# A change to a kernel

A Trainium2 kernel in Tile. Each change is traced through the code before it is run; then its result is given, and at the end why.

## The inputs

From the reference program:

~~~python
D_MODEL = 1024
BATCH = 1
SEQ = 1024
DEPTH = 1
GRID_W = 64
CTX_LEN = 256
HEAD_DIM = 64
ROPE_THETA = 10000.0
NORM_EPS = 1e-6
F32 = jnp.float32
A_HEADS = 4
A_QK = HEAD_DIM
A_V = 2 * HEAD_DIM
A_QBLOCK = 128
B_HEADS = 4
B_DK = HEAD_DIM // 2
B_DV = HEAD_DIM
B_GATE_RANK = 16
B_GATE_TAU = 16.0
B_CHUNK = 64
C_HEADS = 4
C_DH = HEAD_DIM
NA_ROWS = 8
NA_COLS = 16
A_WIDTH = A_HEADS * A_V
B_WIDTH = B_HEADS * B_DV
C_WIDTH = C_HEADS * C_DH
MIX_WIDTH = A_WIDTH + B_WIDTH + C_WIDTH
IN_SIZES = (A_HEADS * 2 * A_QK, A_HEADS * 2 * A_QK, A_WIDTH,
            B_HEADS * B_DK, B_HEADS * B_DK, B_WIDTH, B_WIDTH, 2 * B_GATE_RANK,
            C_WIDTH, C_WIDTH, C_WIDTH)
IN_WIDTH = sum(IN_SIZES)
N_GROUPS = 4
EXPERTS_PER_GROUP = 8
N_EXPERTS = N_GROUPS * EXPERTS_PER_GROUP
TOP_K = 2
EXPERT_HIDDEN = 512
MOE_BLOCK = 128
kernel_name = 'hybrid_prefix_diffusion_trunk'
_drawn_inputs = setup_inputs
def setup_inputs(seed: int = 0) -> dict:
    key = jax.random.key(seed)
    ks = jax.random.split(key, 23)
    D = D_MODEL
    def nrm(k, shape, s):
        return jax.random.normal(k, shape, F32) * s
    return {
        'x': nrm(ks[0], (BATCH, SEQ, D), 1.0),
        'c': nrm(ks[1], (BATCH, D), 1.0),
        'ctx': nrm(ks[2], (BATCH, CTX_LEN, D), 1.0),
        'c_ctx': nrm(ks[3], (D,), 1.0),
        'w_mod': nrm(ks[4], (DEPTH, D, 6 * D), 0.5 * D ** -0.5),
        'b_mod': nrm(ks[5], (DEPTH, 6 * D), 0.02),
        'norm1_g': 1.0 + nrm(ks[6], (DEPTH, D), 0.02),
        'norm2_g': 1.0 + nrm(ks[7], (DEPTH, D), 0.02),
        'w_in': nrm(ks[8], (DEPTH, D, IN_WIDTH), D ** -0.5),
        'w_out': nrm(ks[9], (DEPTH, MIX_WIDTH, D), MIX_WIDTH ** -0.5),
        'diff_lambda': nrm(ks[10], (DEPTH, 4, A_QK), 0.1),
        'diff_sub_g': 1.0 + nrm(ks[11], (DEPTH, A_V), 0.02),
        'gla_w_decay': nrm(ks[12], (DEPTH, 2, B_GATE_RANK, B_HEADS * B_DK), B_GATE_RANK ** -0.5),
        'gla_b_decay': nrm(ks[13], (DEPTH, 2, B_HEADS * B_DK), 0.1),
        'gla_norm_g': 1.0 + nrm(ks[14], (DEPTH, B_DV), 0.02),
        'na_rel_bias': nrm(ks[15], (DEPTH, C_HEADS, 2 * NA_ROWS - 1, 2 * NA_COLS - 1), 0.02),
        'w_router_group': nrm(ks[16], (DEPTH, D, N_GROUPS), D ** -0.5),
        'b_router_group': nrm(ks[17], (DEPTH, N_GROUPS), 0.01),
        'w_router_expert': nrm(ks[18], (DEPTH, D, N_EXPERTS), D ** -0.5),
        'b_router_expert': nrm(ks[19], (DEPTH, N_EXPERTS), 0.01),
        'w_expert_up': nrm(ks[20], (DEPTH, N_EXPERTS, D, 2 * EXPERT_HIDDEN), D ** -0.5),
        'w_expert_down': nrm(ks[21], (DEPTH, N_EXPERTS, EXPERT_HIDDEN, D), EXPERT_HIDDEN ** -0.5),
        'final_g': 1.0 + nrm(ks[22], (D,), 0.02),
    }
def setup_inputs(seed=0):
    import zlib
    import numpy as np
    out = dict(_drawn_inputs(seed))
    spreads = {}
    factors = {'norm1_g': 8.0,
     'norm2_g': 4.216,
     'diff_lambda': 3.938,
     'diff_sub_g': 29.65,
     'gla_w_decay': 2.784,
     'gla_b_decay': 7.327,
     'gla_norm_g': 8.0,
     'na_rel_bias': 184.585,
     'b_router_group': 21.416,
     'b_router_expert': 21.74,
     'final_g': 24.428}
    for name, (base, spread) in spreads.items():
        noise = np.random.default_rng([zlib.crc32(name.encode()), seed]).standard_normal(out[name].shape)
        drawn = base * np.exp(spread * noise) if base else spread * noise
        out[name] = jnp.asarray(drawn.astype(out[name].dtype))
    for name, factor in factors.items():
        out[name] = (out[name] * factor).astype(out[name].dtype)
    return out
~~~

## The kernel

This version passes the check below. Parts that the changes do not touch are left out, as marked.

~~~python
import numpy as np
from contextlib import ExitStack
import concourse.bass as bass
import concourse.tile as tile
from concourse import mybir
from concourse.bass import ds
F32 = mybir.dt.float32
F32R = mybir.dt.float32r
I32 = mybir.dt.int32
U32 = mybir.dt.uint32
AF = mybir.ActivationFunctionType
OP = mybir.AluOpType
AX = mybir.AxisListType
PSUM = bass.MemoryType.PSUM
DRAM = bass.MemoryType.DRAM
D = 1024
T = 1024
L = 256
TL = T + L
NT = 8
NTL = 10
EPS = 1e-6
E = 32
H = 512
CAP = 128
NOV = 16
TCH = [(0, 512), (512, 512), (1024, 256)]
# ... lines 28 to 30 left out
def body(nc, tc, d, tap=None, upto=None):
# ... lines 32 to 36 left out
    def dmab(t, src):
        nc.sync.dma_start(t, src)
    G = ctx.enter_context(tc.tile_pool(name="G", bufs=1))
# ... lines 40 to 50 left out
    ident = G.tile([128, 128], F32, name="ident")
# ... lines 52 to 55 left out
        for _ in range(3):
# ... lines 57 to 64 left out
    def run(g):
        for _ in g:
            pass
# ... lines 68 to 71 left out
    QB, KB, GB, VBc, RBc, QN, KN, VNc, QA, KA, VAc = OFFS
    MbS = tc.tile_pool(name="Mb", bufs=1, side="right")
    rbm = MbS.__enter__().tile([128, NT, 256], F32, name="rbm")
    mixB = rbm.rearrange("p t (j q) -> p t j q", j=2)
# ... lines 76 to 80 left out
    hp = HP.enter_context(tc.tile_pool(name="hp", bufs=1))
    hh = hp.tile([128, 8, TL], F32R, name="hh")
    hl = hp.tile([128, 8, TL], F32R, name="hl")
    wp = HP.enter_context(tc.tile_pool(name="wp", bufs=2))
    w_in = d["w_in"].rearrange("(k p) f -> p k f", p=128)
    def load_w(c0):
        wh = wp.tile([128, 8, 256], F32R, name="wh")
        wl = wp.tile([128, 8, 256], F32R, name="wl")
        for z in range(2):
            s = slice(4 * z, 4 * z + 4)
            raw = wp.tile([128, 4, 256], F32, name="raw")
            dmab(raw, w_in[:, s, c0:c0 + 256])
            nc.scalar.copy(wh[:, s], raw)
            nc.vector.tensor_sub(wl[:, s], raw, wh[:, s].bitcast(F32))
        return wh, wl
    cact = G.tile([128, 8, 2], F32, name="cact")
    one1 = G.tile([128, 1], F32, name="one1")
# ... lines 98 to 101 left out
    m3 = P1.enter_context(tc.tile_pool(name="m3", bufs=2, side="right"))
    pj1 = P1.enter_context(tc.tile_pool(name="pj1", bufs=5, space=PSUM))
    ps1 = P1.enter_context(tc.tile_pool(name="ps1", bufs=2, space=PSUM))
# ... lines 105 to 114 left out
    nc.vector.tensor_mul(cact, cc, ce)
    xn = m1.tile([128, NTL, D], F32, name="xn")
# ... lines 117 to 121 left out
    def load_x(t0, t1):
        for t in range(t0, t1):
            dmab(xn[:, t, :], d["x"][t * 128:(t + 1) * 128, :] if t < NT else d["ctx"][(t - NT) * 128:(t - NT + 1) * 128, :])
    def load_mod(i):
        for u in range(4):
# ... lines 127 to 148 stand in the diff
            for m in range(2):
                for j in range(2):
                    c = 4 * s + 2 * m + j
                    nc.tensor.matmul(pm[:, c:c + 1], lhsT=a[s][:, m, 128 * j:128 * j + 128], rhs=one1, start=True,
                                     stop=True, skip_group_check=True)
        k0 = slice(2 * i, 2 * i + 2)
        for s in range(2):
            nc.vector.tensor_add(mS[:, s, k0], pm[:, 4 * s:4 * s + 2], bm0[:, 0, k0])
            nc.vector.scalar_tensor_tensor(aS[:, s, k0], pm[:, 4 * s + 2:4 * s + 4], 1.0, bm0[:, 1, k0], op0=OP.add,
                                           op1=OP.add)
            nc.vector.tensor_mul(aS[:, s, k0], aS[:, s, k0], g1T[:, k0])
    def x_norm(t0, nt):
        for t in range(t0, t0 + nt):
            junk = m3.tile([128, 512], F32, name="h32", bufs=3)
            s2_ = m3.tile([128, 2], F32, name="s2_", bufs=4)
            for z in range(2):
                nc.scalar.activation(junk, xn[:, t, 512 * z:512 * z + 512], AF.Square, accum_out=s2_[:, z:z + 1])
            nc.vector.tensor_add(ss[:, t:t + 1], s2_[:, 0:1], s2_[:, 1:2])
        v_ = ss[:, t0:t0 + nt]
        nc.vector.tensor_scalar(v_, v_, 1.0 / D, EPS, op0=OP.mult, op1=OP.add)
        rsqrt(v_, rt[:, 0, t0:t0 + nt], rt[:, 1, t0:t0 + nt])
        for t in range(t0, t0 + nt):
            nc.vector.tensor_scalar(xn[:, t, :], xn[:, t, :], rt[:, 0, t:t + 1], None, op0=OP.mult)
    QKP = [(0, 0), (128, 0), (0, 1), (128, 1), (128, 2)]
    pq = {x: pj1.tile([128, 512], F32, name="pj") for x in QKP}
    def h_make(k, ci):
        t0, n = TCH[ci]
        s = 1 if ci == 2 else 0
        pt = ps1.tile([128, 512], F32, name="pt")
        for u in range(n // 128):
# ... lines 179 to 185 stand in the diff
        for c in (0, 128):
            if (c, ci) not in pq:
                continue
            ps = pq[c, ci]
            a, b = wh0[:, k, c:c + 128], wl0[:, k, c:c + 128]
            x, y = hh[:, k, t0:t0 + n], hl[:, k, t0:t0 + n]
            nc.tensor.matmul(ps[:, :n], lhsT=a, rhs=x, start=(k == 0), stop=False)
            nc.tensor.matmul(ps[:, :n], lhsT=a, rhs=y, start=False, stop=False)
# ... lines 194 to 216 stand in the diff
        if c == 0:
            nc.scalar.activation(qbT[:, t0:t0 + n], ps[:, :n], AF.Copy, scale=32.0 ** -0.5)
        else:
            nc.scalar.copy(kbT[:, t0:t0 + n], ps[:, :n])
    P1.__exit__(None, None, None)
    BI = ExitStack()
    bi = BI.enter_context(tc.tile_pool(name="bi", bufs=1, side="right"))
    vb = bi.tile([128, NTL, 256], F32, name="vb")
    cum = [bi.tile([128, TL], F32, name=f"cum{z}") for z in range(2)]
    S8 = [bi.tile([128, NT, 64], F32, name=f"S8{z}") for z in range(2)]
# ... lines 227 to 232 left out
    wq = SW.enter_context(tc.tile_pool(name="wq", bufs=1))
    st = {}
    def proj_t(wh, wl, c, t0, n):
        ps = pj.tile([128, 512], F32, name="pj")
        for k in range(8):
            a, b = wh[:, k, c:c + 128], wl[:, k, c:c + 128]
            x, y = hh[:, k, t0:t0 + n], hl[:, k, t0:t0 + n]
# ... lines 240 to 245 stand in the diff
        for k in range(8):
            a, b = hh[:, k, t * 128:(t + 1) * 128], hl[:, k, t * 128:(t + 1) * 128]
# ... lines 248 to 258 stand in the diff
        wl = wq.tile([128, 8, 288], F32R, name="wl")
        dmab(raw, w_in[:, :, GB:GB + 288])
        for z in range(4):
            s = slice(2 * z, 2 * z + 2)
            nc.scalar.copy(wh[:, s], raw[:, s])
            nc.vector.tensor_sub(wl[:, s], raw[:, s], wh[:, s].bitcast(F32))
# ... lines 265 to 288 stand in the diff
                                             ps.rearrange("p (r b c) -> p b r c", b=4, r=8), AF.Copy, scale=0.125)
                    else:
                        nc.scalar.copy(e32[:, :n], ps[:, :n])
                    ehi = st["p"].tile([128, 512], F32R, name="ehi")
                    elo = st["p"].tile([128, 512], F32R, name="elo")
                    nc.scalar.copy(ehi[:, :n], e32[:, :n])
                    nc.vector.tensor_sub(elo[:, :n], e32[:, :n], ehi[:, :n].bitcast(F32))
# ... lines 296 to 308 stand in the diff
                    for x, y, op in ((pa, pb, OP.subtract), (pb, pa, OP.add)):
                        t1 = st["p"].tile([128, 512], F32, name="t1")
                        t2 = st["p"].tile([128, 512], F32, name="t2")
                        nc.vector.tensor_mul(t1, x, C_)
                        nc.vector.tensor_mul(t2, y, S_)
                        nc.gpsimd.tensor_tensor(t1, t1, t2, op=op)
                        rs.append(t1)
                else:
                    rs = [st["p"].tile([128, 512], F32, name=f"t{i + 1}") for i in range(2)]
                    nc.scalar.copy(rs[0][:, :n], pa[:, :n])
                    nc.scalar.copy(rs[1][:, :n], pb[:, :n])
                for z, r in enumerate(rs):
# ... lines 321 to 326 left out
                    else:
                        nc.scalar.copy(ehi[:, :n], r[:, :n])
                        nc.vector.tensor_sub(elo[:, :n], r[:, :n], ehi[:, :n].bitcast(F32))
# ... lines 330 to 336 stand in the diff
        ST.__exit__(None, None, None)
        ST2 = ST.enter_context(ExitStack())
        rp = ST2.enter_context(tc.tile_pool(name="rp", bufs=1))
# ... lines 340 to 343 left out
        st["p"] = ST2.enter_context(tc.tile_pool(name="st3", bufs=2))
    def chain():
# ... lines 346 to 348 left out
        w, job, before = nxt, job_rb, None
        for c0, job_n, before_n in jobs + [(None, None, None)]:
# ... lines 351 to 353 left out
            for i, cost in enumerate(job(*w)):
                if i == 0 and job_n:
                    w_n = load_vg() if c0 is None else load_w(c0)
                yield cost
            w, job, before = w_n, job_n, before_n
        yield from last_steps()
    main = chain()
    def take(us):
        got = 0.0
        while got < us - 0.01:
            c = next(main, None)
            if c is None:
# ... lines 366 to 368 left out
    def merge(*gens):
        done = [0.0] * len(gens)
        live = set(range(len(gens)))
        while live:
            i = min(live, key=lambda k: done[k])
            try:
                done[i] += next(gens[i][0]) / gens[i][1]
            except StopIteration:
                live.discard(i)
    run(take(8 * 2.6))
    run(take(10 * 2.9))
    SW.__exit__(None, None, None)
    st["p"] = ST.enter_context(tc.tile_pool(name="st2", bufs=2))
    SM = ExitStack()
    mm = SM.enter_context(tc.tile_pool(name="mm", bufs=1))
    PB = ExitStack()
    pb = PB.enter_context(tc.tile_pool(name="pb", bufs=1, space=PSUM))
    def gen_m():
# ... lines 387 to 394 stand in the diff
                    dmab(wm, wmv[:, k:k + 2, 2 * D + 512 * q:2 * D + 512 * q + 512])
                    if k == 0:
                        nc.vector.tensor_scalar(a[0], wm[:, 0], cact[:, k, 0:1], None, op0=OP.mult)
                    else:
                        nc.vector.scalar_tensor_tensor(a[0], wm[:, 0], cact[:, k, 0:1], a[0], op0=OP.mult, op1=OP.add)
                elif k == 1:
                    nc.scalar.activation(a[1], wm[:, 1], AF.Copy, scale=cact[:, k, 0:1])
                elif k == 3:
                    nc.vector.scalar_tensor_tensor(a[0], wm[:, 1], cact[:, k, 0:1], a[0], op0=OP.mult, op1=OP.add)
                else:
                    pr = mm.tile([128, 512], F32, name="pr")
                    nc.scalar.activation(pr, wm[:, 1], AF.Copy, scale=cact[:, k, 0:1])
# ... lines 407 to 418 stand in the diff
        nc.scalar.copy(rows, pt[:32, :128])
        nc.sync.dma_start(MR.rearrange("a b (c q) -> (a b c) q", q=128), rows)
        yield 1
    SC = 1.0 / 16.0
    def gen_s():
        S1 = ExitStack()
        bs = S1.enter_context(tc.tile_pool(name="bs", bufs=1, side="right"))
        wdec = bs.tile([32, 2, 128], F32, name="wdec")
        dmab(wdec, d["wdec"])
        bdec = bs.tile([128, 2], F32, name="bdec")
        dmab(bdec, d["bdecT"])
        gbT = bs.tile([32, TL], F32, name="gbT")
        for t0, n in TCH:
            pt = pb.tile([128, 512], F32, name="pl", bufs=2)
# ... lines 433 to 439 stand in the diff
            for t0, n in TCH:
                ps = pb.tile([128, 512], F32, name="pl", bufs=2)
                nc.tensor.matmul(ps[:, :n], lhsT=wdec[:, z, :], rhs=gbT[:, t0:t0 + n], start=True, stop=True)
                nc.scalar.activation(za[:, t0:t0 + n], ps[:, :n], AF.Identity, bias=bdec[:, z:z + 1])
# ... lines 444 to 447 left out
            rst = bs.tile([128, TL], F32, name="zn")
# ... lines 449 to 458 left out
        bs = S2.enter_context(tc.tile_pool(name="bt", bufs=2, side="right"))
        grow = bs.tile([128, 256], F32, name="grow", bufs=1)
        dmab(grow, bass.AP(tensor=d["gla_g"].tensor, offset=d["gla_g"].offset, ap=[[0, 128], [0, 4], [1, 64]]))
        oF = bs.tile([128, NT * 256], F32, name="oF", bufs=1)
        rF = rbm.rearrange("p t f -> p (t f)")
        def gate_part(z):
            s = slice(512 * z, 512 * z + 512)
            nc.scalar.activation(oF[:, s], rF[:, s], AF.Exp, scale=-1.0)
            nc.vector.tensor_scalar(oF[:, s], oF[:, s], 1.0, None, op0=OP.add)
            nc.vector.reciprocal(oF[:, s], oF[:, s])
            nc.gpsimd.tensor_mul(rF[:, s], rF[:, s], oF[:, s])
            nc.gpsimd.tensor_mul(rbm[:, 2 * z:2 * z + 2], rbm[:, 2 * z:2 * z + 2], grow[:, None, :].to_broadcast([128, 2, 256]))
        tot, dec, prev = [], [], [None, None]
        for z in range(2):
            cv = cum[z].rearrange("p (c u i) -> p c u i", u=2, i=64)
            end = 63 if z == 0 else 0
            t_ = bs.tile([128, NTL, 1], F32, name=f"tot{z}", bufs=1)
            nc.vector.tensor_add(t_, cv[:, :, 0, end:end + 1], cv[:, :, 1, end:end + 1])
            e_ = bs.tile([128, NTL, 1], F32, name=f"dec{z}", bufs=1)
            nc.scalar.activation(e_, t_, AF.Exp, scale=SC)
            tot.append(t_)
# ... lines 480 to 488 stand in the diff
            end = 63 if z == 0 else 0
            ek = bs.tile([128, 4, 2, 64], F32, name="ek")
            nc.vector.tensor_tensor(ek[:, :m, far, :], cv[:, :, far, end:end + 1].to_broadcast([128, m, 64]),
                                    cv[:, :, far, :], op=OP.subtract)
            nc.vector.tensor_tensor(ek[:, :m, near, :], tot[z][:, c0:c1].to_broadcast([128, m, 64]), cv[:, :, near, :],
                                    op=OP.subtract)
# ... lines 495 to 524 stand in the diff
    def gen_l():
        BL = ExitStack()
        bl = BL.enter_context(tc.tile_pool(name="bl", bufs=2, side="right"))
        lmask = bl.tile([128, 5, 32], I32, name="lmask", bufs=1)
        dmab(lmask, d["lmask"])
        hmask = bl.tile([128, 256], F32, name="hmask", bufs=1)
        dmab(hmask, d["hmask"])
        qbd = []
        for i in range(2):
            q_ = bl.tile([128, 4, N], F32, name=f"qbd{i}", bufs=1)
# ... lines 535 to 537 left out
        state = {}
        def prep(g, lv, hm, n_):
            cols = slice(g * N, (g + 1) * N)
            Q = qbd[n_ % 2]
            K = kbT[:, cols]
            if hm:
                n = N // (2 * hm)
                f = Fc[:, cols].rearrange("p (n u i) -> p n u i", u=2, i=hm)
                b = Bc[:, cols].rearrange("p (n u i) -> p n u i", u=2, i=hm)
                eqt = bl.tile([128, N], F32, name="eqt")
                ev = eqt.rearrange("p (n u i) -> p n u i", u=2, i=hm)
                fm = f[:, :, 0, hm - 1:hm].to_broadcast([128, n, hm])
                bm = b[:, :, 1, 0:1].to_broadcast([128, n, hm])
                if hm == 64:
# ... lines 552 to 557 left out
                if hm > 1:
                    ekt = bl.tile([128, N], F32, name="ekt")
                    kv = ekt.rearrange("p (n u i) -> p n u i", u=2, i=hm)
# ... lines 561 to 570 left out
                    p = slice(32 * h, 32 * h + 32)
                    nc.scalar.activation(Q[p, h, :], qbT[p, cols], AF.Copy, scale=2.0)
            return K, Q
        def products(g, lv, hm, K, Q):
            if lv == 0:
                state["AT"] = bl.tile([128, GT, 4, 128], F32, name="AT", bufs=1)
                state["AD"] = bl.tile([128, GT, 4, 32], F32, name="AD", bufs=1)
            AT = state["AT"]
            ADf = state["AD"].rearrange("p c h t -> p (c h) t")
            if hm <= 32:
                x_ = 1 if hm == 32 else 0
                pl = pb.tile([128, 512], F32, name="pl", bufs=2)[:, :GT * 128].rearrange("p (a b) -> p a b", b=32)
                for c in range(GT):
                    for j in range(4):
                        s0, t0 = c * 128 + 32 * j, c * 128 + 32 * (j ^ x_)
                        nc.tensor.matmul(pl[32 * j:32 * j + 32, 4 * c:4 * c + 4, :], lhsT=K[:, s0:s0 + 32],
                                         rhs=Q[:, :, t0:t0 + 32], start=(c == 0), stop=(c == GT - 1),
                                         skip_group_check=True)
                if hm == 0:
                    nc.scalar.copy(ADf, pl)
                elif hm < 32:
                    nc.vector.copy_predicated(ADf, lmask[:, lv - 1, None, :].to_broadcast([128, GT * 4, 32]), pl)
                else:
                    for j in range(4):
                        p = slice(32 * j, 32 * j + 32)
                        ATj = AT[p].rearrange("p c h t -> p (c h) t")
                        nc.scalar.copy(ATj[:, :, 32 * (j ^ 1):32 * (j ^ 1) + 32], pl[p])
                        nc.gpsimd.tensor_copy(ATj[:, :, 32 * j:32 * j + 32], ADf[p])
            else:
                pl = pb.tile([128, 512], F32, name="pl", bufs=2).rearrange("p (a b) -> p a b", b=64)
                for c in range(GT):
                    for u in range(2):
                        s0, t0 = c * 128 + 64 * u, c * 128 + 64 * (1 - u)
                        nc.tensor.matmul(pl[64 * u:64 * u + 64, 4 * c:4 * c + 4, :], lhsT=K[:, s0:s0 + 64],
                                         rhs=Q[:, :, t0:t0 + 64], start=(c == 0), stop=(c == GT - 1),
                                         skip_group_check=True)
                for u in range(2):
                    p = slice(64 * u, 64 * u + 64)
                    ATu = AT[p].rearrange("p c h t -> p (c h) t")
                    nc.scalar.copy(ATu[:, :, 64 * (1 - u):64 * (1 - u) + 64], pl[p])
        def queries(g):
            qx = []
            for z in range(2):
                cv = cum[z].rearrange("p (c u i) -> p c u i", u=2, i=64)[:, GT * g:GT * g + GT]
                near, far = (0, 1) if z == 0 else (1, 0)
                end = 63 if z == 0 else 0
                eq = bl.tile([128, GT, 2, 64], F32, name=f"eq{z}")
                nc.vector.tensor_tensor(eq[:, :, far, :], cv[:, :, far, :],
                                        cv[:, :, near, end:end + 1].to_broadcast([128, GT, 64]), op=OP.add)
# ... lines 620 to 625 left out
        def out(g, qx):
            AT = state["AT"]
            oB = bl.tile([128, GT, 256], F32, name="oB")
            for c in range(GT):
                cg = g * GT + c
                sb = []
                for z in range(2):
                    s_ = bl.tile([128, 4, 64], F32, name=f"sb{z}", bufs=1)
# ... lines 634 to 639 stand in the diff
                    nc.tensor.matmul(po[:, 64 * h:64 * h + 64], lhsT=AT[:, c, h, :], rhs=vb[:, cg, 64 * h:64 * h + 64],
                                     start=(h == 0), stop=False, skip_group_check=True)
# ... lines 642 to 648 stand in the diff
            sq = bl.tile([128, GT, 256], F32, name="sq", bufs=1)
            nc.gpsimd.tensor_mul(sq, oB, oB)
            sB = bl.tile([128, GT * 4], F32, name="sB")
            nc.vector.tensor_reduce(sB, sq.rearrange("p c (h v) -> p (c h) v", v=64), axis=AX.X, op=OP.add)
            nc.vector.tensor_scalar(sB, sB, 1.0 / 64, EPS, op0=OP.mult, op1=OP.add)
            rB = bl.tile([128, 2, GT * 4], F32, name="rB")
# ... lines 655 to 669 stand in the diff
                yield from g_
        levels = [(g, lv, hm) for g in range(NT // GT) for lv, hm in enumerate((0, 1, 2, 4, 8, 16, 32, 64))]
        pend = prep(*levels[0], 0)
        tail = iter(())
        for n_, (g, lv, hm) in enumerate(levels):
            nxt_ = prep(*levels[n_ + 1], n_ + 1) if n_ + 1 < len(levels) else None
            yield 1
            if hm == 32:
                qx = queries(g)
            products(g, lv, hm, *pend)
            pend = nxt_
            yield 1
            next(tail, None)
# ... lines 683 to 692 stand in the diff
    def gen_c():
        vc = c2.tile([128, 2, 256], F32, name="vc", bufs=1)
        dmab(vc, VN[T:TL].rearrange("(t p) f -> p t f", p=128))
        units = [(hp_, w, j) for hp_ in range(2) for w in range(8) for j in range(2)]
# ... lines 697 to 709 left out
        def load_win(hp_, w):
            rb_, cb_, r0, c0 = geo(w)
# ... lines 712 to 724 left out
        def scores(u):
            hp_, w, j = u
            kk, master = heads[hp_]
            rb_, cb_, r0, c0 = geo(w)
# ... lines 729 to 738 left out
            for z in range(2):
                q = cq[:, z, j, :]
                first = z == 0
# ... lines 742 to 755 left out
        def trans(u, s):
            pt = pc.tile([128, 640], F32, name="cps")
            for i in range(5):
                nc.tensor.transpose(pt[:, i * 128:(i + 1) * 128], s[:, i * 128:(i + 1) * 128], ident)
            pT = c2.tile([128, 640], F32, name="cpT")
            nc.scalar.copy(pT, pt)
            pend[u] = pT
        def values(hp_, w):
            rb_, cb_, r0, c0 = geo(w)
            vw = win[hp_, w][2]
            po = pc.tile([128, 128], F32, name="cpo", bufs=1)
            for i in range(5):
                for j in range(2):
                    h = 2 * hp_ + j
                    vv = vc[:, i, 64 * h:64 * h + 64] if i < 2 else vw[:, i - 2, 64 * h:64 * h + 64]
                    nc.tensor.matmul(po[64 * j:64 * j + 64, :], lhsT=vv, rhs=pend[hp_, w, j][:, i * 128:(i + 1) * 128],
# ... lines 772 to 812 stand in the diff
            nc.scalar.copy(mh, mix)
            nc.vector.tensor_sub(ml, mix, mh.bitcast(F32))
            for n in range(2):
                cs = slice(512 * n, 512 * n + 512)
                ps = pj.tile([128, 512], F32, name="pj")
                for k in range(2):
                    nc.tensor.matmul(ps, lhsT=mh[:, k, :], rhs=hi[:, k, cs], start=(k == 0), stop=False)
# ... lines 820 to 826 stand in the diff
    qtl = {}
    def load_q(t, g):
        q = qtl[t, g] = late["aq"].tile([128, 2, 4, 128], F32R, name="aq")
# ... lines 830 to 832 left out
                dmab(q[64 * half:64 * half + 64, z].bitcast(F32), src)
    def last_steps():
# ... lines 835 to 841 stand in the diff
                        xp.tile([128, E], I32, name="gidx"), xp.tile([128, NOV], I32, name="sido"),
                        xp.tile([128, NOV], I32, name="gido"), xp.tile([1, NOV], I32, name="bexp"),
                        xp.tile([1, 1], I32, name="novt"), xp.tile([128, NT, 36], F32, name="lg"),
                        xp.tile([128, E], F32, name="run"), xp.tile([128, E], F32, name="acc"))
        ap_ = A.enter_context(tc.tile_pool(name="ap", bufs=1))
        late["aq"] = A.enter_context(tc.tile_pool(name="aq", bufs=2))
# ... lines 848 to 860 stand in the diff
                dmab(kk[i].bitcast(F32), KS.rearrange("z i q t -> (z i) q t")[:, i, :])
            dmab(va[:, :, 128 * h:128 * h + 128], vsrc[:, :, 128 * h:128 * h + 128])
        load_q(0, 1)
        yield from g
    W_S1, W_S2 = 72.0, 52.0
    merge((take(W_S1), W_S1), (gen_m(), 41.0), (gen_s(), 44.0))
    SM.__exit__(None, None, None)
    S0.__exit__(None, None, None)
    merge((take(W_S2), W_S2), (gen_l(), 105.0))
# ... lines 870 to 872 left out
    McS = tc.tile_pool(name="Mc", bufs=1, side="right")
    mixC = McS.__enter__().tile([128, 2, T], F32, name="mixC")
# ... lines 875 to 884 stand in the diff
    MbS.__exit__(None, None, None)
    PJ.__exit__(None, None, None)
    xp, x1, kk, va = late["xp"], late["x1"], late["kk"], late["va"]
    iot, gate, gmx, eid, rk, sidx, gidx, sido, gido, bexp, novt, lg, run_, acc = late["tabs"]
# ... lines 889 to 896 left out
    w2 = O2.enter_context(tc.tile_pool(name="w2", bufs=2, side="right"))
# ... lines 898 to 901 left out
    dmab(lamv, bass.AP(tensor=dl.tensor, offset=dl.offset, ap=[[0, 128], [64, 4], [1, 64]]))
# ... lines 903 to 964 left out
    def a_trans(u, c0, nn):
        if c0 == 0:
            u.eT = a2.tile([128, TL], F32, name="eT")
        pt = apt()
# ... lines 969 to 973 left out
        u.po = po
# ... lines 975 to 984 left out
    class Til:
# ... lines 986 to 989 left out
        def small(self, name, shape, bufs=2):
# ... lines 991 to 1003 left out
        def mixt(self):
            pt = apt()
# ... lines 1006 to 1044 left out
        def ht(self, g):
            if g == 0:
                self.hT = w2.tile([128, 8, 128], F32, name="hT", bufs=1)
            pt = apt()
# ... lines 1049 to 1111 left out
    units = [Unit(t, h) for t in range(NT) for h in range(4)]
# ... lines 1113 to 1115 left out
    PA, PB = 8, 1
# ... lines 1117 to 1127 left out
    with tc.manual_schedule(engines={ET.PE, ET.DVE, ET.Activation}):
        for i in range(NU + 1):
# ... lines 1130 to 1187 left out
            if 1 <= i <= 4:
                wout_part(i - 1, 128 * (i - 1), wah, wal, w2.tile([128, D], F32, name="h2"), m2b)
# ... lines 1190 to 1246 left out
    def overflow_tables():
# ... lines 1248 to 1282 left out
        bs = e1.tile([1, NOV], F32, name="bs")
        V.tensor_reduce(bs, be, axis=AX.X, op=OP.add)
# ... lines 1285 to 1306 left out
        for n_ in range(2 * NT):
# ... lines 1308 to 1318 left out
    rw = Ex.enter_context(tc.tile_pool(name="rw", bufs=10))
    sp = Ex.enter_context(tc.tile_pool(name="sp", bufs=5))
    e1 = Ex.enter_context(tc.tile_pool(name="e1", bufs=1))
# ... lines 1322 to 1329 left out
    def split(raw):
        hi = sp.tile([128, D], F32R, name="whi")
        lo = sp.tile([128, D], F32R, name="wlo")
# ... lines 1333 to 1335 left out
    def e_gather(gi_, xg):
# ... lines 1337 to 1341 left out
        for g in range(2):
            pt = pe.tile([128, 4, 128], F32, name="ept")
# ... lines 1344 to 1350 left out
    def e_load(src, n):
        out = []
        for kk in range(n):
            raw = rw.tile([128, 2, D], F32, name="wraw")
# ... lines 1355 to 1357 left out
    def e_mm(ps, raws, ah, al):
        nk = 2 * len(raws)
        for k in range(nk):
            hi, lo = split(raws[k // 2][:, k % 2, :])
# ... lines 1362 to 1374 left out
    def e_down(raws, sg, si_):
        pt = pe.tile([128, 4, 128], F32, name="ept")
# ... lines 1377 to 1382 left out
        py = pd.tile([128, D], F32, name="epy")
# ... lines 1384 to 1423 left out
        for n_, t_ in (("gate", gate), ("sidx", sidx), ("gidx", gidx), ("sido", sido), ("gido", gido), ("novt", novt), ("bexp", bexp)):
# ... lines 1425 to 1456 left out
def _columns():
# ... lines 1458 to 1467 left out
    parts = [("QB", o["qb"] + r(128)), ("KB", o["kb"] + r(128)), ("GB", o["gb"] + r(32)), ("VB", o["vb"] + r(256)),
# ... lines 1469 to 1471 left out
    for _, c in parts:
# ... lines 1473 to 1475 left out
PERM, OFFS = _columns()
def _constants():
# ... lines 1478 to 1487 left out
    for hm in (1, 2, 4, 8, 16):
# ... lines 1489 to 1493 left out
    for w in range(8):
        rb, cb = divmod(w, 4)
        r0, c0 = 4 * rb, (0, 8, 24, 32)[cb]
# ... lines 1497 to 1555 left out
~~~

## The check

Each version is built for the chip and then run in the instruction-level simulator with its race detector on. The run must end, and the outputs must be finite and agree with the reference within bounds. A version can fail by a data race, a semaphore race, a deadlock, NaN or inf, wrong values, a read of memory that it has not written, or a refusal by the build. The simulator fills memory that was never written with NaN and refuses most reads of bytes that still belong to an earlier tile. Tile gives a tile its slot at its first write; tiles of one tag take their slots in the order in which the code first writes them, while other ready work may be reordered; a deadlock over slots is found when the kernel is built.

## Change 1, to the kernel above

~~~diff
--- before.py
+++ after.py
@@ -127,22 +127,20 @@
             wm = wms[i, u] = m3.tile([128, 2, 2, 256], F32, name="wm", bufs=4)
             for m in range(2):
                 dmab(wm[:, :, m, :], wmv[:, 2 * u:2 * u + 2, D * m + 256 * i:D * m + 256 * i + 256])
-    def mod_sums(i):
-        a = [m3.tile([128, 2, 256], F32, name=f"ma{s}", bufs=1) for s in range(2)]
+    def mod_sums(i, a):
         for k in range(8):
             w = wms[i, k // 2][:, k % 2]
             if k == 0:
                 nc.vector.tensor_scalar(a[0], w, cact[:, 0, 0:1], None, op0=OP.mult)
                 nc.scalar.activation(a[1], w, AF.Copy, scale=cact[:, 0, 1:2])
-                continue
-            nc.vector.scalar_tensor_tensor(a[0], w, cact[:, k, 0:1], a[0], op0=OP.mult, op1=OP.add)
-            if i == 0 or k % 2:
-                nc.vector.scalar_tensor_tensor(a[1], w, cact[:, k, 1:2], a[1], op0=OP.mult, op1=OP.add)
             else:
+                nc.vector.scalar_tensor_tensor(a[0], w, cact[:, k, 0:1], a[0], op0=OP.mult, op1=OP.add)
                 pr = m3.tile([128, 2, 256], F32, name="mp", bufs=1)
                 nc.scalar.activation(pr, w, AF.Copy, scale=cact[:, k, 1:2])
                 nc.gpsimd.tensor_add(a[1], a[1], pr)
-        return a
+            yield
+    def sums_tile():
+        return [m3.tile([128, 2, 256], F32, name=f"ma{s}", bufs=1) for s in range(2)]
     def mod_cols(i, a):
         pm = ps1.tile([128, 512], F32, name="pm", bufs=1)
         for s in range(2):
@@ -179,7 +177,7 @@
             nc.tensor.transpose(pt[:, u * 128:(u + 1) * 128], xn[:, t0 // 128 + u, k * 128:(k + 1) * 128], ident)
         h32 = m3.tile([128, 512], F32, name="h32", bufs=3)
         nc.scalar.activation(h32[:, :n], pt[:, :n], AF.Identity, bias=mS[:, s, k:k + 1], scale=aS[:, s, k:k + 1])
-        nc.scalar.copy(hh[:, k, t0:t0 + n], h32[:, :n])
+        (nc.scalar.copy if ci == 2 else nc.vector.tensor_copy)(hh[:, k, t0:t0 + n], h32[:, :n])
         nc.vector.tensor_sub(hl[:, k, t0:t0 + n], h32[:, :n], hh[:, k, t0:t0 + n].bitcast(F32))
     def qk_add(k, ci):
         t0, n = TCH[ci]
@@ -194,23 +192,30 @@
             nc.tensor.matmul(ps[:, :n], lhsT=b, rhs=x, start=False, stop=(k == 7))
     load_x(0, 4)
     load_mod(0)
+    x_norm(0, 4)
+    sums = sums_tile()
+    run(mod_sums(0, sums))
+    wh0, wl0 = load_w(QB)
     load_x(4, NTL)
-    wh0, wl0 = load_w(QB)
-    x_norm(0, 4)
-    sums = mod_sums(0)
     x_norm(4, 4)
     x_norm(8, 2)
     steps = [(k, ci) for i in range(4) for ci in range(3) for k in (2 * i, 2 * i + 1)]
+    more = iter(())
     for n_, (k, ci) in enumerate(steps):
         if n_ % 6 == 0:
+            run(more)
             mod_cols(n_ // 6, sums)
             if n_ < 18:
                 load_mod(n_ // 6 + 1)
-                sums = mod_sums(n_ // 6 + 1)
+                sums = sums_tile()
+                more = mod_sums(n_ // 6 + 1, sums)
+            else:
+                nxt = load_w(RBc)
         h_make(k, ci)
+        next(more, None)
+        next(more, None)
         if n_:
             qk_add(*steps[n_ - 1])
-    nxt = load_w(RBc)
     qk_add(*steps[-1])
     for (c, ci), ps in pq.items():
         t0, n = TCH[ci]
@@ -240,6 +245,8 @@
             nc.tensor.matmul(ps[:, :n], lhsT=a, rhs=x, start=(k == 0), stop=False)
             nc.tensor.matmul(ps[:, :n], lhsT=a, rhs=y, start=False, stop=False)
             nc.tensor.matmul(ps[:, :n], lhsT=b, rhs=x, start=False, stop=(k == 7))
+            if k % 2 and k < 7:
+                yield 1.3 * n / 512
         return ps
     def proj_k(wh, wl, t, n):
         ps = pj.tile([128, 512], F32, name="pj")
@@ -248,11 +255,14 @@
             nc.tensor.matmul(ps[:, :n], lhsT=a, rhs=wh[:, k, :], start=(k == 0), stop=False)
             nc.tensor.matmul(ps[:, :n], lhsT=a, rhs=wl[:, k, :], start=False, stop=False)
             nc.tensor.matmul(ps[:, :n], lhsT=b, rhs=wh[:, k, :], start=False, stop=(k == 7))
+            if k == 3:
+                yield 1.3
         return ps
     def job_rb(wh, wl):
         for t in range(NT):
-            nc.scalar.copy(rbm[:, t, :], proj_k(wh, wl, t, 256)[:, :256])
-            yield 2.6
+            ps = yield from proj_k(wh, wl, t, 256)
+            nc.scalar.copy(rbm[:, t, :], ps[:, :256])
+            yield 1.3
     def load_vg():
         raw = wq.tile([128, 8, 288], F32, name="raw")
         wh = wq.tile([128, 8, 288], F32R, name="wh")
@@ -265,24 +275,24 @@
         return wh, wl
     def job_vg(wh, wl):
         for t in range(NTL):
-            ps = proj_k(wh, wl, t, 288)
+            ps = yield from proj_k(wh, wl, t, 288)
             nc.scalar.copy(gbt[:, t, :], ps[:, 0:32])
             nc.scalar.copy(vb[:, t, :], ps[:, 32:288])
-            yield 2.9
+            yield 1.6
     def job_tok(dst, off):
         def f(wh, wl):
             for t in range(NTL):
-                ps = proj_k(wh, wl, t, 256)
+                ps = yield from proj_k(wh, wl, t, 256)
                 ev = st["p"].tile([128, 512], F32, name="e32")[:, :256]
                 nc.scalar.copy(ev, ps[:, :256])
                 nc.sync.dma_start(dst[t * 128:(t + 1) * 128, off:off + 256], ev)
-                yield 2.6
+                yield 1.3
         return f
     def job_c(isq):
         def f(wh, wl):
             for c in range(2):
                 for t0, n in TCH[:2 if isq else 3]:
-                    ps = proj_t(wh, wl, c * 128, t0, n)
+                    ps = yield from proj_t(wh, wl, c * 128, t0, n)
                     e32 = st["p"].tile([128, 512], F32, name="e32")
                     if isq:
                         nc.scalar.activation(e32.rearrange("p (b r c) -> p b r c", b=4, r=8),
@@ -296,13 +306,14 @@
                     dst = CQ if isq else CK
                     for z, e in ((0, ehi), (1, elo)):
                         nc.sync.dma_start(dst[z, 2 * c:2 * c + 2, :, t0:t0 + n], e[:, :n].bitcast(F32))
-                    yield 5.2 * n / 512
+                    yield 1.3 * n / 512
         return f
     def job_a(isq, p):
         def f(wh, wl):
             for t0, n in TCH[:2 if isq else 3]:
-                pa = proj_t(wh, wl, 0, t0, n)
-                pb = proj_t(wh, wl, 128, t0, n)
+                pa = yield from proj_t(wh, wl, 0, t0, n)
+                yield 1.3 * n / 512
+                pb = yield from proj_t(wh, wl, 128, t0, n)
                 if t0 < T:
                     C_, S_ = st["cos"][:, t0:t0 + n], st["sin"][:, t0:t0 + n]
                     rs = []
@@ -330,7 +341,7 @@
                     dst = QS if isq else KS
                     for zz, e in ((z, ehi), (z + 2, elo)):
                         nc.sync.dma_start(dst[zz].rearrange("i q t -> q i t")[4 * p:4 * p + 4, :, t0:t0 + n], e[:, :n].bitcast(F32))
-                yield 10.4 * n / 512
+                yield 1.3 * n / 512
         return f
     ST = ExitStack()
     def stage_a():
@@ -387,8 +398,12 @@
         bmT = mm.tile([128, 32], F32, name="bmT")
         dmab(bmT, d["bmT"])
         pm = pb.tile([128, 32], F32, name="pm")
+        def columns(q, a):
+            for j in range(4):
+                nc.tensor.matmul(pm[:, 4 * q + j:4 * q + j + 1], lhsT=a[:, 128 * j:128 * j + 128], rhs=one1,
+                                 start=True, stop=True, skip_group_check=True)
         for q in range(8):
-            a = [mm.tile([128, 512], F32, name=f"acc{z}") for z in range(2)]
+            a = [mm.tile([128, 512], F32, name=f"acc{z}", bufs=2 - z) for z in range(2)]
             for k in range(8):
                 if k % 2 == 0:
                     wm = mm.tile([128, 2, 512], F32, name="wm", bufs=2)
@@ -407,12 +422,16 @@
                     nc.gpsimd.tensor_add(a[1], a[1], pr)
                 if k % 2:
                     yield 1
+                if k == 3 and q:
+                    columns(q - 1, full)
             nc.vector.tensor_add(a[0], a[0], a[1])
+            full = a[0]
             yield 1
-            for j in range(4):
-                nc.tensor.matmul(pm[:, 4 * q + j:4 * q + j + 1], lhsT=a[0][:, 128 * j:128 * j + 128], rhs=one1,
-                                 start=True, stop=True, skip_group_check=True)
+        yield 1
+        columns(7, full)
+        yield 1
         nc.vector.tensor_add(bmT, pm, bmT)
+        yield 1
         pt = pb.tile([128, 512], F32, name="pl", bufs=2)
         nc.tensor.transpose(pt[:32, :128], bmT, ident)
         rows = mm.tile([32, 128], F32, name="rows")
@@ -433,7 +452,7 @@
             for u in range(n // 128):
                 nc.tensor.transpose(pt[:32, 128 * u:128 * u + 128], gbt[:, t0 // 128 + u, :], ident)
             nc.scalar.copy(gbT[:, t0:t0 + n], pt[:32, :n])
-        yield 2
+            yield 1
         for z in range(2):
             za = bs.tile([128, TL], F32, name="za")
             zn = bs.tile([128, TL], F32, name="zn")
@@ -480,9 +499,9 @@
             dec.append(e_)
         parts = [[(8, 10, (8, 9)), (0, 4, (0, 1, 2, 3)), (4, 7, (4, 5, 6))],
                  [(8, 10, (9, 8)), (4, 8, (7, 6, 5, 4)), (1, 4, (3, 2, 1))]]
-        n_ = 0
-        for c0, c1, seq in [x for ab in zip(*parts) for x in ab]:
-            z = n_ % 2
+        flat = [(n % 2, x) for n, x in enumerate(x for ab in zip(*parts) for x in ab)]
+        def part(n_):
+            z, (c0, c1, seq) = flat[n_]
             m = c1 - c0
             cv = cum[z].rearrange("p (c u i) -> p c u i", u=2, i=64)[:, c0:c1]
             near, far = (0, 1) if z == 0 else (1, 0)
@@ -495,30 +514,43 @@
             ekf = ek.rearrange("p c u i -> p (c u i)")
             nc.scalar.activation(ekf[:, :128 * m], ekf[:, :128 * m], AF.Exp, scale=SC)
             nc.vector.tensor_mul(ekf[:, :128 * m], ekf[:, :128 * m], kbT[:, 128 * c0:128 * c1])
-            if n_ in (1, 2, 3, 4):
-                gate_part(n_ - 1)
-            yield 2
-            for c in seq:
+            return ekf
+        def update(z, c, kt):
+            pk = pb.tile([128, 256], F32, name="po", bufs=1)
+            for h in range(4):
+                nc.tensor.matmul(pk[32 * h:32 * h + 32, 0:64], lhsT=kt[:, 32 * h:32 * h + 32],
+                                 rhs=vb[:, c, 64 * h:64 * h + 64], start=True, stop=True, skip_group_check=True)
+            if prev[z] is None:
+                cur = bs.tile([128, 64], F32, name="s0")
+                nc.vector.tensor_copy(cur, pk[:, 0:64])
+            else:
+                after = c + 1 if z == 0 else c - 1
+                if c >= 8:
+                    after = 0 if z == 0 else 7
+                cur = S8[z][:, after, :]
+                nc.vector.scalar_tensor_tensor(cur, prev[z], dec[z][:, c, :], pk[:, 0:64], op0=OP.mult, op1=OP.add)
+            prev[z] = cur
+        ekf = part(0)
+        yield 2
+        wait = None
+        for n_, (z, (c0, c1, seq)) in enumerate(flat):
+            for i, c in enumerate(seq):
                 pt = pb.tile([128, 512], F32, name="pl", bufs=2)
                 nc.tensor.transpose(pt[:, :128], ekf[:, (c - c0) * 128:(c - c0 + 1) * 128], ident)
                 kt = bs.tile([128, 128], F32, name="kt")
                 nc.scalar.copy(kt, pt[:, :128])
-                pk = pb.tile([128, 256], F32, name="po", bufs=1)
-                for h in range(4):
-                    nc.tensor.matmul(pk[32 * h:32 * h + 32, 0:64], lhsT=kt[:, 32 * h:32 * h + 32],
-                                     rhs=vb[:, c, 64 * h:64 * h + 64], start=True, stop=True, skip_group_check=True)
-                if prev[z] is None:
-                    cur = bs.tile([128, 64], F32, name="s0")
-                    nc.vector.tensor_copy(cur, pk[:, 0:64])
-                else:
-                    after = c + 1 if z == 0 else c - 1
-                    if c >= 8:
-                        after = 0 if z == 0 else 7
-                    cur = S8[z][:, after, :]
-                    nc.vector.scalar_tensor_tensor(cur, prev[z], dec[z][:, c, :], pk[:, 0:64], op0=OP.mult, op1=OP.add)
-                prev[z] = cur
+                if i == 0:
+                    ekf_n = part(n_ + 1) if n_ + 1 < len(flat) else None
+                    if n_ < 4:
+                        gate_part(n_)
                 yield 1
-            n_ += 1
+                if wait:
+                    update(*wait)
+                    yield 0.5
+                wait = (z, c, kt)
+            ekf = ekf_n
+        yield 1
+        update(*wait)
         S2.__exit__(None, None, None)
     GT = 2
     N = GT * 128
@@ -634,6 +666,7 @@
                     nc.gpsimd.tensor_mul(s_, S8[z][:, cg, None, :].to_broadcast([128, 4, 64]),
                                          hmask.rearrange("p (h v) -> p h v", h=4))
                     sb.append(s_.rearrange("p h v -> p (h v)"))
+                yield 1
                 po = pb.tile([128, 256], F32, name="po", bufs=1)
                 cc_ = slice(c * 128, c * 128 + 128)
                 for h in range(4):
@@ -642,7 +675,7 @@
                 nc.tensor.matmul(po, lhsT=qx[0][:, cc_], rhs=sb[0], start=False, stop=False, skip_group_check=True)
                 nc.tensor.matmul(po, lhsT=qx[1][:, cc_], rhs=sb[1], start=False, stop=True, skip_group_check=True)
                 nc.scalar.copy(oB[:, c, :], po)
-                yield 2
+                yield 1
             state["oB", g] = oB
         def readout(g):
             oB = state["oB", g]
@@ -655,15 +688,20 @@
             for n_, _ in enumerate(rsqrt_steps(sB, rB[:, 0], rB[:, 1], nc.vector)):
                 if n_ % 4 == 3:
                     yield 0.5
+            def turn(cg, c):
+                pt = pb.tile([128, 512], F32, name="pl", bufs=2)
+                for j in range(2):
+                    nc.tensor.transpose(pt[:, j * 128:j * 128 + 128], oB[:, c, j * 128:(j + 1) * 128], ident)
+                nc.scalar.copy(rbm[:, cg, :], pt[:, :256])
             for c in range(GT):
                 cg = g * GT + c
                 o3 = oB[:, c, :].rearrange("p (a b) -> p a b", b=64)
                 nc.vector.tensor_tensor(o3, o3, rB[:, 0, 4 * c:4 * c + 4, None].to_broadcast([128, 4, 64]), op=OP.mult)
-                nc.gpsimd.tensor_mul(oB[:, c, :], oB[:, c, :], rbm[:, cg, :])
-                pt = pb.tile([128, 512], F32, name="pl", bufs=2)
-                for j in range(2):
-                    nc.tensor.transpose(pt[:, j * 128:j * 128 + 128], oB[:, c, j * 128:(j + 1) * 128], ident)
-                nc.scalar.copy(rbm[:, cg, :], pt[:, :256])
+                nc.vector.tensor_mul(oB[:, c, :], oB[:, c, :], rbm[:, cg, :])
+                yield 0.5
+            yield 0.5
+            for c in range(GT):
+                turn(g * GT + c, c)
                 yield 1
         def late(gens):
             for g_ in gens:
@@ -683,10 +721,6 @@
             if hm == 64:
                 run(tail)
                 tail = late([out(g, qx), readout(g)])
-                if g + 1 < NT // GT:
-                    next(tail)
-                    next(tail)
-                yield 4
         for c in tail:
             yield c
         BL.__exit__(None, None, None)
@@ -772,41 +806,44 @@
                                      start=(i == 0), stop=(i == 4), skip_group_check=True)
             mv = mixC[:, hp_, rb_ * 512:(rb_ + 1) * 512].rearrange("p (r c) -> p r c", c=64)
             nc.vector.tensor_copy(mv[:, :, cb_ * 16:cb_ * 16 + 16], po.rearrange("p (r c) -> p r c", c=16))
-        prev = None
-        for u in units + [None]:
+        prev = full = None
+        for u in units + [None, None]:
             if u is not None:
                 if u[0] not in heads:
                     load_heads(u[0])
                 if u[2] == 0:
                     load_win(*u[:2])
                 s = scores(u)
+            yield 1
+            if full:
+                values(*full)
+                full = None
+                yield 1
             if prev is not None:
                 trans(*prev)
                 if prev[0][2] == 1:
-                    values(*prev[0][:2])
+                    full = prev[0][:2]
             prev = (u, s) if u is not None else None
-            yield 3
+            yield 1
     mrf = MR.rearrange("a b c -> (a b c)")
     def mrow(i):
         return bass.AP(tensor=mrf.tensor, offset=mrf.offset + i * D, ap=[[0, 128], [1, D]])
-    def wout_part(k, row, hi, lo, raw, m2):
+    def wout_part(k, row, hi, lo, raw, m2, fast=False):
         dmab(raw, d["w_out"][row:row + 128, :])
-        nc.gpsimd.tensor_mul(raw, raw, m2)
+        (nc.vector if fast else nc.gpsimd).tensor_mul(raw, raw, m2)
         nc.scalar.copy(hi[:, k, :], raw)
         nc.vector.tensor_sub(lo[:, k, :], raw, hi[:, k, :].bitcast(F32))
     late = {}
-    def wout(row):
-        o1 = late["o1"]
+    def wout(row, t0):
+        o1, x1 = late["o1"], late["x1"]
         hi = o1.tile([128, 2, D], F32R, name="whh", bufs=2)
         lo = o1.tile([128, 2, D], F32R, name="whl", bufs=2)
         for k in range(2):
-            wout_part(k, row + 128 * k, hi, lo, o1.tile([128, D], F32, name="woraw"), late["m2"])
+            wout_part(k, row + 128 * k, hi, lo, x1[:, t0 + k, :], late["m2"], True)
         return hi, lo
-    def gen_o(rows_of, hi, lo, first):
+    def gen_o(rows_of, hi, lo):
         o1, x1 = late["o1"], late["x1"]
         for t in range(NT):
-            if first:
-                dmab(x1[:, t, :], d["x"][t * 128:(t + 1) * 128, :])
             mix = rows_of(t)
             mh = o1.tile([128, 2, 128], F32R, name="mh", bufs=2)
             ml = o1.tile([128, 2, 128], F32R, name="ml", bufs=2)
@@ -820,7 +857,7 @@
                     nc.tensor.matmul(ps, lhsT=mh[:, k, :], rhs=lo[:, k, cs], start=False, stop=False)
                     nc.tensor.matmul(ps, lhsT=ml[:, k, :], rhs=hi[:, k, cs], start=False, stop=(k == 1))
                 nc.vector.tensor_add(x1[:, t, cs], ps, x1[:, t, cs])
-            yield 2.6
+                yield 1.3
     Xp = tc.tile_pool(name="Xp", bufs=1)
     A = ExitStack()
     O1 = ExitStack()
@@ -835,7 +872,7 @@
         ST.__exit__(None, None, None)
         HP.__exit__(None, None, None)
         late["xp"] = xp = Xp.__enter__()
-        late["x1"] = xp.tile([128, NT, D], F32, name="x1")
+        late["x1"] = x1 = xp.tile([128, NT, D], F32, name="x1")
         late["tabs"] = (xp.tile([128, 192], F32, name="iot"), xp.tile([128, 2, NT], F32, name="gate"),
                         xp.tile([128, 3, NT], F32, name="gmx"), xp.tile([128, 2, NT], F32, name="eid"),
                         xp.tile([128, 2, NT], F32, name="rk"), xp.tile([128, E], I32, name="sidx"),
@@ -848,13 +885,17 @@
         late["o1"] = o1 = O1.enter_context(tc.tile_pool(name="o1", bufs=1))
         late["m2"] = m2 = o1.tile([128, D], F32, name="m2")
         dmab(m2, mrow(0))
-        wB = wout(512)
+        wB = wout(512, 4)
+        def load_x1(t0, t1):
+            for t in range(t0, t1):
+                dmab(x1[:, t, :], d["x"][t * 128:(t + 1) * 128, :])
+        load_x1(0, 4)
+        late["wC"] = wout(768, 6)
+        load_x1(4, 8)
         late["kk"] = kk = [ap_.tile([128, TL], F32R, name=f"ak{i}") for i in range(8)]
         late["va"] = va = ap_.tile([128, NTL, 512], F32, name="av")
         vsrc = VA.rearrange("(t p) f -> p t f", p=128)
-        g = gen_o(lambda t: mixB[:, t], *wB, True)
-        yield next(g)
-        late["wC"] = wout(768)
+        g = gen_o(lambda t: mixB[:, t], *wB)
         load_q(0, 0)
         for h in range(4):
             for i in (2 * h, 2 * h + 1):
@@ -875,10 +916,10 @@
     CS = ExitStack()
     c2 = CS.enter_context(tc.tile_pool(name="c2", bufs=2, side="right"))
     pc = CS.enter_context(tc.tile_pool(name="pc", bufs=2, space=PSUM))
-    merge((main, 114.0), (gen_c(), 99.0))
+    merge((main, 114.0), (gen_c(), 95.0))
     out_tap("mixB", mixB.rearrange("p t j q -> p j t q"))
     out_tap("mixC", mixC)
-    run(gen_o(lambda t: mixC[:, :, t * 128:(t + 1) * 128], *late["wC"], False))
+    run(gen_o(lambda t: mixC[:, :, t * 128:(t + 1) * 128], *late["wC"]))
     CS.__exit__(None, None, None)
     O1.__exit__(None, None, None)
     McS.__exit__(None, None, None)
~~~

### Trace

1. The hunks, in order.
- a. `mod_sums(i, a)` becomes a generator; odd-column sums for k>0 always go through `mp` (bufs=1) and GpSimd; `sums_tile` allocates `ma0`, `ma1` (bufs=1).
- b. `h_make`: the `hh` copy moves to `nc.vector.tensor_copy` for ci 0 and 1; the output is F32R.
- c. Prologue reordered; `more` is interleaved with `h_make`; `load_w(RBc)` moves to n_=18 (tags `wh`, `wl`, `raw`, bufs=2).
- d. `proj_t`, `proj_k` and the jobs yield inside an accumulation group (tag `pj`).
- e. `gen_m`: `columns` is deferred; `acc0` bufs=2, `acc1` bufs=1; PSUM `pm`.
- f. `gen_s`: `part` runs one ahead (`ek`), `update` one behind (`kt`, `po`, `pl`, `s0`, `S8`).
- g. `out` gains a yield; `readout` splits into multiplies and `turn` (`pl`, `rbm`); two `next(tail)` calls are removed.
- h. `gen_c`: `values` is delayed (`cpT`, `win`, `heads`, `cpo`).
- i. `wout` stages through `x1`; `load_x1` is new; `wC` moves earlier; yields and weights change.

2. Hunks a and c, `ma` slots. At n_=0, `run(more)` is empty, `mod_cols(0, sums)` traces its reads of generation 0, and only then does `sums_tile()` create generation 1. Its first write comes at `next(more)` after `h_make(0,0)`. Two nexts per step cover k=0..7 at n_=0..3, and `run(more)` at n_=6 finds it exhausted before `mod_cols(1, sums)`. The same holds at n_=12 and n_=18. The single slot is always freed by readers traced earlier.

3. `wm` (bufs=4): `load_mod(i+1)` takes four slots whose readers `run(more)` has already traced. No cycle.

4. `load_w(RBc)` at n_=18: `wh0` holds slot 0 until `qk_add(*steps[-1])`, and the new `wh` takes slot 1. The next `load_w` needs slot 0 and is traced inside `chain`, after the last `qk_add`. Both `raw` slots were consumed in the first call. Two live tiles fit two slots.

5. Hunk b. Is a VectorE copy into F32R legal, and does the split stay exact? The neighbour `nc.vector.tensor_sub(hl[...], h32, hh.bitcast(F32))` already writes an F32R tile in SBUF from VectorE, so the output dtype is accepted on that engine. If the copy rounds, `hl` holds the residue. If it does not, `hl` is zero and the product depends on how TensorE reads F32R; the Trainium skill does not say. Tile orders the copy before the subtraction that reads `hh`. This remains a small risk.

6. Hunk d. An open group keeps its `pj` tile, and the Trainium skill, page PSUM, states that a first matmul clears written-bits only in its own bank and quadrants; other generators write other tiles. Costs per unit: `job_rb` 1.3+1.3 = 2.6, `job_vg` 1.3+1.6 = 2.9, `job_c` 4×1.3 = 5.2, `job_a` 8×1.3 = 10.4. All equal the old totals. So `take(8 * 2.6)` still ends at t=7 of `job_rb`, and `take(10 * 2.9)` ends after the last `vb` copy, before `SW` closes. In `chain`, `i == 0` now fires after four k steps of the first group; the new weights take the other slot.

7. Where do the later takes stop? `take(72)` now ends after 56 units of 1.3 if all chunks are full, possibly mid-group. The pools closed there are `SM` and `S0`; `main` uses `pj`, `wp` and `st["p"]`, none printed as belonging to them. Lines 870 to 872 are left out. `last_steps` reads `MR` and `mixB`. The jobs list is left out, but the printed costs give QN 20.8, KN 26, VN 26, VA 52, QA 41.6, KA 52, about 218, above 72+52 = 124. `last_steps` therefore runs in the third merge, after `gen_m` and `gen_l` end.

8. Hunk e. `acc0` for q=0 sits in slot 0, q=1 in slot 1. `columns(0, full)` is traced at q=1, k=3, before q=2 writes slot 0. At q=7, k=3 `columns(6)` runs, and `columns(7, full)` follows the loop: all 32 columns of `pm` are written before `tensor_add(bmT, pm, bmT)`. Each matmul has `start=True` and clears bits, not data. The pool grows by 512×4 = 2048 bytes per partition; the total cannot be formed because tiles are left out.

9. Hunk f. `ek` has bufs=2. `part(1)` takes slot 1 at n_=0; `part(2)` at n_=1, i=0 takes slot 0, whose readers are the transposes of n_=0, all traced. `kt`: kt A, then kt B, `update(A)`, then kt C reuses A's slot after A's matmuls. `update` order per z is unchanged: z=0 runs c=8 into `s0`, c=9 into `S8[0][:,0]`, c=0 into index 1, up to c=6 into index 7. `s0` is live for both z at most, two slots. The final `update(*wait)` handles c=1, z=1, writing index 0. `gate_part(0..3)` still runs once each, with `oF` written before it is read. `po` is written and read inside one `update` with no yield.

10. Hunk g. `tail` now advances by `next(tail, None)`, once per level. Do `AT` and `AD` (bufs=1) close a cycle? At g+1, lv=0, `products` creates a new `AT` and writes only `ADf`; old `AD` was last read at hm=32. Then next #1 starts `out(g)`, which executes `AT = state["AT"]`.

11. That line runs at the first `next`, because `out` is a generator. In the old code the first `next(tail)` came directly after `tail = late(...)`, when `state["AT"]` still held group g. That call is removed. For g=0: hm=64 builds `tail`, the loop moves to (1, lv 0), `products` executes `state["AT"] = bl.tile(...)`, and then `next(tail, None)` binds `AT` to the tile of group 1.

12. The new tile is first written at hm=32, level 6. Next #1 (lv 0) stops at the added `yield 1`. Next #2 (lv 1) traces `matmul(po[...], lhsT=AT[:, c, h, :], ...)` for c=0; next #4 (lv 3) does so for c=1. Both precede level 6, so TensorE reads a tile with no write under that name. With bufs=1 the only slot holds group 0's `AT`, whose bytes belong to an earlier tile. This repeats for g=1 and g=2; g=3 drains after the loop with the right tile. The read happens on every schedule. A tile read before it has a slot may already be stopped at build; the Trainium skill does not say.

13. Rest of g: `turn` overwrites `rbm[:, cg, :]` after the multiply that reads it. Any remaining steps drain at `run(tail)`.

14. Hunk h. `cpT` has bufs=2. `trans(w,0)` and `trans(w,1)` fill both slots; in the next trip `values(*full)` precedes `trans(w+1,0)`. `load_win` for w+1 is traced one trip before `values(w)`, and that for w+2 after it, so two windows are live. The second `None` trip emits the last `values`. `s` tiles: `scores(u)` and `prev`, two live as before.

15. Hunk i. `wout(512, 4)` stages in `x1[:, 4:6]`, `wout(768, 6)` in `x1[:, 6:8]`; `load_x1(4, 8)` overwrites them afterwards, ordered by Tile behind the copy and subtraction. All eight rows hold x before `gen_o` adds. `whh` and `whl` hold two live tiles in two slots.

16. Weighing. The certain fault is step 12: `out(0)` binds group 1's unwritten `AT` and feeds it to a matmul. Steps 5 and 8 leave only possible faults. The forecast is a failure as a read of memory not written under that name, with a build refusal or NaN as lesser alternatives.

Verdict before the run: it reads memory that it has not written, or goes out of bounds (chance of passing: 3 in 100).

### Result

The version read memory that it had not written, or went out of bounds.

~~~text
RuntimeError: Attempt to read data for sbuf tensor AT_2820 (id: 328) accessed memory that's potentially conflicting with
  - pr_2426 (line 420, 
~~~

## Trying a fix

Steps 11 and 12 found this fault: `AT_2820` is a tile that the late `AT = state["AT"]` hands to the matmul before its first write. `pr_2426`, line 420, is an earlier holder of those bytes; the message is cut there. Binding at `out(g, qx)`'s call keeps the delay.

~~~diff
--- before.py
+++ after.py
@@ -656,6 +656,5 @@
                 qx.append(eqf)
             return qx
-        def out(g, qx):
-            AT = state["AT"]
+        def out(g, qx, AT):
             oB = bl.tile([128, GT, 256], F32, name="oB")
             for c in range(GT):
@@ -721,5 +720,5 @@
             if hm == 64:
                 run(tail)
-                tail = late([out(g, qx), readout(g)])
+                tail = late([out(g, qx, state["AT"]), readout(g)])
         for c in tail:
             yield c
~~~

The argument is evaluated at level 7 of group g, so both products read that group's `AT`. With one step per level, its last matmul is traced at level 3 of the next group, before the new `AT` takes the single slot at level 6. `sb` and `eq` also have their readers traced before reuse. The build already fitted the tiles. What remains is code that the simulator has not reached: the delayed `values` and the staging through `x1`. Chance of passing: 88 in 100.

The patched version passed the check.

The run confirms that binding `AT` when `out` is called cures the fault; the patched version was not run on a chip. It adds no order and gives up nothing of the change: `out` still advances one step per level. No other printed place needs the same mending, because `state["oB", g]` is keyed by group. The list of code not yet reached was short: the split `readout` with its `turn` comes after `out(0)` and had not been reached either. The run passed all the hunks together, so none is proven alone.

## Why change 1 failed

A generator's opening lines run at its first `next`, and an entry read there has the value of that moment; this comes from the code. The deciding refusal, of a read of bytes that still belong to an earlier tile, comes from the check's statement. Before the change, the `next(tail)` directly after `late(...)` bound the current group's tile.

By the code, groups 0 to 2 multiply by a tile not yet written; what a chip would return was not run, and nothing printed shows it.

The trace in hindsight. The forecast was right, and steps 10 to 12 decided it. One detail of step 12 is not confirmed: that the slot's bytes belong to group 0's `AT`; the conflict printed is with `gen_m`'s `pr`, and the rest of the list is not shown. The result settles two doubts: the build refused neither the read nor the space growth of step 8. The patched version keeps the VectorE F32R copy and passed, which closes step 5 for the simulator only. Step 7 rested on the left-out jobs list. Step 3 named the wrong caller: the readers of `wm` are traced by `run(mod_sums(0, sums))` for the first set and by `next(more)` for the later ones, and `run(more)` finds nothing left; its conclusion holds. Step 6 was false in one detail: "after four k steps" holds for `proj_k` only, since `proj_t` first yields at k=1, after two; nothing turned on it.

To carry over. When a change moves or removes the first `next` of a generator, find what its opening lines bind from shared state such as `state["AT"]`, and check whether another routine reassigns that entry before the new first `next`. If the entry then names a tile that is still not written where it is read, the read is of unwritten memory; if it names another tile, written by then, the values can be wrong.
